# Two-layer token-mixing trunk with a dense FFN and routed experts

A Trainium2 kernel in Tile, and a series of changes to it. Each change is traced through the code, then its result is given.

The kernel runs two mixing layers, a dense FFN after the first and eight routed experts after the second, on 256 tokens held in SBUF as x. Most weights flow through Stream: DMAs on the sync queue fill a ring of 14 raw tiles, pump cuts them into units, get hands a unit to the matmuls and done returns it. In the expert loop each of the 56 chunks forms gate and up products in PSUM, multiplies silu of one by the other into a room.s buffer, transposes that into a room.ah buffer with turn, and accumulates the down product in room.y and room.yx. After an expert's seventh chunk cut_y copies the sums to SBUF and splits them into yh and yl, and combine adds them, weighted by gate, to x. The framework's tracked dependencies order the engines, and pool slots bound how many tiles of one tag are live.

## The inputs

The reference program's inputs, by name, type and shape:

~~~text
x: float32 [1, 256, 1024]
norm1_g: float32 [2, 1024]
w_in: float32 [2, 1024, 1792]
pool_w: float32 [2, 4, 64, 64]
pool_scale: float32 [2, 256]
gm_norm_g: float32 [2, 384]
gm_ws: float32 [2, 4, 128, 128]
gm_b: float32 [2, 4, 128]
conv_dw_w: float32 [2, 31, 384]
conv_dw_b: float32 [2, 384]
conv_ln_g: float32 [2, 384]
conv_ln_b: float32 [2, 384]
conv_pw_w: float32 [2, 384, 384]
conv_pw_b: float32 [2, 384]
w_out: float32 [2, 1024, 1024]
norm2_g: float32 [2, 1024]
ffn_wg: float32 [1, 1024, 2816]
ffn_wu: float32 [1, 1024, 2816]
ffn_wd: float32 [1, 2816, 1024]
moe_router: float32 [1, 1024, 8]
moe_wg: float32 [1, 8, 1024, 3584]
moe_wu: float32 [1, 8, 1024, 3584]
moe_wd: float32 [1, 8, 3584, 1024]
final_g: float32 [1024]
~~~

## The kernel

This version passes the check below. Parts that the changes do not touch are left out, as marked.

~~~python
from collections import deque
from contextlib import ExitStack
import numpy as np
import concourse.bass as bass
import concourse.tile as tile
from concourse import mybir
from concourse._compat import with_exitstack
F32 = mybir.dt.float32
F32R = mybir.dt.float32r
I32 = mybir.dt.int32
AF = mybir.ActivationFunctionType
ALU = mybir.AluOpType
AX = mybir.AxisListType
P = 128
D = 1024
S = 256
NT = 2
DEPTH = 2
KD = D // P
DC = 384
NCT = DC // P
HEADS = 4
HD = DC // HEADS
CW = 31
DPOOL = 256
DFF = 2816
NFC = DFF // 256
E = 8
DFE = 3584
NEC = DFE // 512
EPS = 1e-6
QW = 1024
WINDOWS = (2, 4, 8, 16)
HALO = 16
GROUPS = (("c0", 256), ("c1", 256), ("c2", 256), ("a", DPOOL), ("v", DC), ("u", DC))
LOOKAHEAD = 4
RAW = 2048
NRAW = 14
HALF = 64
QUARTER = 32
CAP = HALF + QUARTER
POOLED = 'vvvppppppvppvvvvppvvpp'
ZQ = 3
NSIDE = 12
FILL = [(11, 0), (4, 0), (1, 0), (21, 0), (0, 0), (0, 0), (18, 7), (0, 13), (0, 3), (11, 13), (1, 0), (0, 0), (0, 0), (0, 0), (3, 0), (6, 0), (99, 99)]
PC_DW = 0
PC_DWB = PC_DW + NCT * CW
PC_LNG = PC_DWB + NCT
PC_LNB = PC_LNG + NCT
PC_PWB = PC_LNB + NCT
PC_PS = PC_PWB + NCT
PC_GMB = PC_PS + 2
PC_N = PC_GMB + HEADS
CC_ID = 0
CC_TRI = CC_ID + P
CC_IOTA = CC_TRI + P
CC_LT = CC_IOTA + P
CC_N = CC_LT + E * E
CM_F = 0
CM_H = CM_F + 4 * P
CM_P = CM_H + 4 * HALO
CM_N = CM_P + 4 * HALO
class Stream:
    def __init__(self, load, split, chunks, slots):
        self.load, self.split = load, split
        self.pieces, self.units = [], []
        for ap, sizes, *more in chunks:
            whole = bool(more and more[0])
            per = more[1] if len(more) > 1 else max(1, RAW // max(sizes))
            at = 0
            for j in range(0, len(sizes), per):
                group = sizes[j:j + per]
                off = 0
                for n in group:
                    self.units.append((len(self.pieces), off, n, off + n == sum(group), whole))
                    off += n
                b, at0 = (ap, at) if len(ap.shape) == 2 else (ap[at // RAW], at % RAW)
                self.pieces.append(b[:, at0:at0 + off])
                at += off
        self.tiles, self.parts, self.slots = {}, {}, deque(slots)
        self.loaded = self.cut = self.used = self.freed = 0
    def mark(self):
        return dict(self.tiles), dict(self.parts), deque(self.slots), self.loaded, self.cut, self.used, self.freed
    def back(self, mark):
        tiles, parts, slots, self.loaded, self.cut, self.used, self.freed = mark
        self.tiles, self.parts, self.slots = dict(tiles), dict(parts), deque(slots)
    def loads(self, upto=None):
        while self.slots and self.loaded < min(len(self.pieces) if upto is None else upto, len(self.pieces)):
            self.tiles[self.loaded] = self.slots.popleft()
            self.load(self.tiles[self.loaded], self.pieces[self.loaded])
            self.loaded += 1
    def release(self, i):
        self.slots.append(self.tiles.pop(i))
        self.loads()
    def pump(self, ahead=LOOKAHEAD, pool=False):
        while self.cut < min(self.freed + ahead, len(self.units)):
            i, off, n, last, whole = self.units[self.cut]
            src = self.tiles[i][:, off:off + n]
            self.parts[self.cut] = src if whole else self.split(src, n, pool)
            self.cut += 1
            if last and not whole:
                self.release(i)
    def get(self):
        self.used += 1
        return self.parts.pop(self.used - 1)
    def done(self, pool=False):
        i, _, _, last, whole = self.units[self.freed]
        self.freed += 1
        if last and whole:
            self.release(i)
        self.pump(pool=pool)
@with_exitstack
def trunk_kernel(ctx, tc, x_in, w_in, w_out, ffn_gu, ffn_d, moe_g, moe_u, moe_d, router,
                 params, gains, gm_gain, gm_wsT, pool_w, conv_pw, consts, pool_m, out):
    nc = tc.nc
    PS = bass.MemoryType.PSUM
    con = ctx.enter_context(tc.tile_pool(name="con", bufs=1))
    raw = ctx.enter_context(tc.tile_pool(name="raw", bufs=1))
    spl = ctx.enter_context(tc.tile_pool(name="spl", bufs=LOOKAHEAD))
    acc = ctx.enter_context(tc.tile_pool(name="acc", bufs=4, space=PS))
    gup = ctx.enter_context(tc.tile_pool(name="gup", bufs=2, space=PS))
    tpp = ctx.enter_context(tc.tile_pool(name="tpp", bufs=2, space=PS))
    wk = ctx.enter_context(tc.tile_pool(name="wk", bufs=2))
    hp = ctx.enter_context(tc.tile_pool(name="hp", bufs=1))
    ctx.enter_context(tc.manual_schedule())
    V, A, G, T = nc.vector, nc.scalar, nc.gpsimd, nc.tensor
    ring = [raw.tile([P, RAW], F32, name="wraw%d" % i) for i in range(NRAW)]
    def load(w, src):
        nc.sync.dma_start(out=w[:, :src.shape[1]], in_=src)
    def split(src, n, pool):
        hi = spl.tile([P, QW], F32R, tag="whi", name="whi")
        lo = spl.tile([P, QW], F32R, tag="wlo", name="wlo")
        A.activation(hi[:, :n], src, AF.Copy)
        (G if pool else V).tensor_tensor(out=lo[:, :n], in0=src, in1=hi[:, :n], op=ALU.subtract)
        return hi, lo
    chunks = []
    for l in range(DEPTH):
        col = 0
        for _, width in GROUPS:
            n = QW // width * width
            chunks.append((w_in[l][:, col * KD:(col + width) * KD], [n] * (width * KD // n), False,
                           RAW // n if l or col > 256 else 1))
            col += width
        for i in range(2):
            chunks.append((w_out[l, i], [QW] * 4, i == 0))
        if l == 0:
            for c in range(NFC + 1):
                if c < NFC:
                    chunks.append((ffn_gu[c], [QW] * 4))
                if c:
                    chunks.append((ffn_d[c - 1], [QW] * 2))
    def expert_chunks(opening):
        ch = []
        last = E * NEC
        for i in range(last + 1):
            per = 1 if i >= last - 1 else 2
            if i < last:
                ch += [(w[i // NEC, i % NEC], [QW] * 4, bool(i) or w is moe_u or not opening, per)
                       for w in (moe_g, moe_u)]
            if i:
                ch.append((moe_d[(i - 1) // NEC, (i - 1) % NEC], [QW] * 3 + [512] * 2 if i == last else [QW] * 4,
                           True, per))
        return ch
    W = Stream(load, split, chunks + expert_chunks(True), ring)
    cst = con.tile([P, CC_N], F32, name="cst")
    A.dma_start(out=cst[:], in_=consts)
    ident = cst[:, CC_ID:CC_ID + P]
    tri = cst[:, CC_TRI:CC_TRI + P]
    iota1 = cst[:, CC_IOTA:CC_IOTA + P]
    x = con.tile([P, NT, D], F32, name="x")
    def load_x(t):
        for hf in range(2):
            nc.sync.dma_start(out=x[:, t, hf * 512:(hf + 1) * 512],
                              in_=x_in[t * P:(t + 1) * P, hf * 512:(hf + 1) * 512])
    par = con.tile([P, DEPTH, PC_N], F32, name="par")
    mh = con.tile([P, 1], F32, name="mh")
    V.memset(mh[:], -0.5)
    one = con.tile([P, 1], F32, name="one")
    V.memset(one[:], 1.0)
    ones = one[:].broadcast_to([P, P])
    rt = con.tile([P, KD, E], F32, name="rt")
    sel = con.tile([P, NT, E], F32, name="sel")
    gate = con.tile([P, NT, E], F32, name="gate")
    pos = con.tile([P, NT, E], F32, name="pos")
    def split_x(ps, hi, lo):
        A.activation(hi, ps, AF.Copy)
        V.tensor_tensor(out=lo, in0=ps, in1=hi, op=ALU.subtract)
    def mm3(ps, xh, xl, wh, wl, start, stop):
        T.matmul(ps, xh, wh, start=start, stop=False)
        T.matmul(ps, xh, wl, start=False, stop=False)
        T.matmul(ps, xl, wh, start=False, stop=stop)
    def mm_unit(ps, xh, xl, w, k0, n, width, last=KD, started=False):
        for kk in range(n):
            sl = slice(kk * width, (kk + 1) * width)
            k = k0 + kk
            mm3(ps, xh[:, k, :], xl[:, k, :], w[0][:, sl], w[1][:, sl],
                k == 0 and not started, k == last - 1)
    def rsqrt(dst, src, scalar1, op0):
        V.tensor_scalar(out=dst, in0=src, scalar1=scalar1, scalar2=EPS, op0=op0, op1=ALU.add)
        G.tensor_tensor(out=dst, in0=dst, in1=mh[:], op=ALU.pow)
    def gain(i):
        g = wk.tile([P, D], F32, tag="gain", name="gain", bufs=2)
        nc.sync.dma_start(out=g[:], in_=gains[i:i + 1, :].broadcast_to([P, D]))
        return g
    def transposes(src, n):
        ps = tpp.tile([P, 4, P], F32, tag="tp", name="tps")
        for j in range(n):
            T.transpose(ps[:, j, :], src[:, j * P:(j + 1) * P], ident)
        return ps
    def rms_start(t, hold=None):
        hs = hold[0][t] if hold else [wk.tile([P, 512], F32, tag="h", name="h", bufs=3) for _ in range(2)]
        return hs, wk.tile([P, 2], F32, tag="ss", name="ss"), hold and hold[1]
    def rms_half(t, hf, state, add=None):
        hs, ss, g = state
        sl = slice(hf * 512, (hf + 1) * 512)
        xs = x[:, t, sl]
        if add is not None:
            V.tensor_tensor(out=xs, in0=add[:], in1=xs, op=ALU.add)
        if g:
            V.tensor_tensor(out=hs[hf][:], in0=xs, in1=g[:, sl], op=ALU.mult)
        A.activation(add[:] if g else hs[hf][:], xs, AF.Square, scale=1.0 / 32.0, accum_out=ss[:, hf:hf + 1])
    def rms_root(state):
        ss = state[1]
        rsqrt(ss[:, 0:1], ss[:, 0:1], ss[:, 1:2], ALU.add)
    def rms_end(t, g, state):
        hs, ss, left = state
        if left:
            return hs, ss
        for hf in range(2):
            sl = slice(hf * 512, (hf + 1) * 512)
            V.scalar_tensor_tensor(out=hs[hf][:], in0=x[:, t, sl], scalar=ss[:, 0:1], in1=g[:, sl],
                                   op0=ALU.mult, op1=ALU.mult)
        return hs
    def rms(t, g, add=None, hold=None):
        state = rms_start(t, hold)
        for hf in range(2):
            rms_half(t, hf, state, add and add[hf])
        rms_root(state)
        return rms_end(t, g, state)
    def across(name, t, shape=(KD, P), dtype=F32R):
        return hp.tile([P, *shape], dtype, tag="%s%d" % (name, t), name=name)
    def flipper():
        hh, hl = [None] * NT, [None] * NT
        def put(t, hs):
            hh[t], hl[t] = across("hh", t), across("hl", t)
            for q in range(2):
                ps = transposes(hs[q], 4)
                split_x(ps[:], hh[t][:, 4 * q:4 * q + 4, :], hl[t][:, 4 * q:4 * q + 4, :])
        return hh, hl, put
    def small_loads(l, mx, stage):
        if stage == 0:
            if l == 0:
                nc.sync.dma_start(out=par[:], in_=params)
            mx.gm_g = mx.pool.tile([P, DC], F32, name="gm_g")
            nc.sync.dma_start(out=mx.gm_g[:], in_=gm_gain[l:l + 1, :].broadcast_to([P, DC]))
            mx.wsT = mx.pool.tile([P, HEADS, P], F32, name="wsT")
            nc.sync.dma_start(out=mx.wsT[:], in_=gm_wsT[l])
        else:
            mx.cm = mx.pool.tile([P, CM_N], F32, name="cm")
            nc.sync.dma_start(out=mx.cm[:], in_=pool_m)
            mx.pbd = mx.pool.tile([P, 2, P], F32, name="pbd")
# ... lines 262 to 267 left out
    def mixing(l, mx, hh, hl, second):
        pool = mx.pool
        tmp = lambda name: wk.tile([P, 512], F32, tag="h", name=name, bufs=3)
        small = lambda name: pool.tile([P, S], F32, tag="th", name=name, bufs=3)
        cb = pool.tile([P, NCT, CW - 1 + S], F32, name="cb")
        mix_f = pool.tile([P, NT, 4, P], F32, name="mixf")
        banks = [gup.tile([P, 2, S], F32, tag="gu", name="ps_conv") for _ in range(2)]
        sums = [banks[c % 2][:, c // 2, :] for c in range(NCT)]
        part = pool.tile([P, S], F32, name="part")
        waiting, side = [], []
        plan = iter(FILL)
        def fill():
            n, m = next(plan)
            for f in side[:m]:
                f()
            del side[:m]
            while n and any(q for _, q in waiting):
                c, q = max(((c, q) for c, q in waiting if q), key=lambda w: (w[0] % 2 != fill.last, len(w[1])))
                fill.last = c % 2
                q.pop(0)()
                n -= 1
        fill.last = None
        turn = [0]
        def done():
            W.done(pool=POOLED[min(turn[0], len(POOLED) - 1)] == "p")
            turn[0] += 1
        def tap(c, k, n):
# ... lines 295 to 297 left out
            if k < n:
                if k == 0:
                    A.activation(part[:], i, AF.Identity, scale=wcol, bias=bias)
                else:
                    pt = pool.tile([P, S], F32, tag="pt", name="pt", bufs=3)
# ... lines 303 to 311 left out
        def conv(c, n=0):
            rest = [lambda k=k: tap(c, k, n) for k in range(n, CW)]
            side.extend(lambda k=k: tap(c, k, n) for k in range(n))
            if n:
                side.append(lambda: waiting.append((c, rest)))
            else:
                waiting.append((c, rest))
        def glu_a(ps):
            pv = ps[:].rearrange("p (t n) -> p t n", t=NT)
            th = small("th")
            tv = th[:].rearrange("p (t n) -> p t n", t=NT)
            A.activation(tv, pv[:, :, P:], AF.Tanh, scale=0.5)
            V.scalar_tensor_tensor(out=tv, in0=tv, scalar=1.0, in1=pv[:, :, :P], op0=ALU.add, op1=ALU.mult)
            return th
        def glu_b(c, th):
            ps = transposes(th, NT)
            A.activation(cb[:, c, CW - 1:], ps[:, :NT, :].rearrange("p t n -> p (t n)"), AF.Copy, scale=0.5)
        def narrow(ps, t):
            return ps[:, t * 256:(t + 1) * 256]
        G.memset(cb[:, :, :CW - 1], 0.0)
        pc = [acc.tile([P, 512], F32, tag="acc", name="ps_c") for _ in range(2)]
# ... lines 333 to 344 left out
        mx.pw = wk.tile([P, NCT, DC], F32, tag="gain", name="pw", bufs=2)
        nc.sync.dma_start(out=mx.pw[:], in_=conv_pw[l])
        ps = acc.tile([P, 512], F32, tag="acc", name="ps_c")
# ... lines 348 to 360 left out
        pa = acc.tile([P, 512], F32, tag="acc", name="ps_a")
# ... lines 362 to 373 left out
        pv = [acc.tile([P, 512], F32, tag="acc", name="ps_v") for _ in range(NT)]
# ... lines 375 to 389 left out
        for t in range(NT):
            v = tmp("vn")[:, :DC]
            ss = pool.tile([P, 1], F32, tag="ssv", name="ssv", bufs=2)
# ... lines 393 to 396 left out
        pu = [acc.tile([P, 512], F32, tag="acc", name="ps_u") for _ in range(NT)]
        pz = [None] * NT
        for q in range(4):
# ... lines 400 to 410 left out
            if q == ZQ:
                for t in range(NT):
                    pz[t] = acc.tile([P, 512], F32, tag="acc", name="ps_z")
# ... lines 414 to 425 left out
        po = [[acc.tile([P, 512], F32, tag="acc", name="ps_o") for _ in range(2)] for _ in range(NT)]
        def out_unit(q, hf):
            u = W.get()
            for t in range(NT):
                for kk in range(2):
                    T.matmul(po[t][hf][:], mix_f[:, t, 2 * q + kk, :], u[:, kk * 512:(kk + 1) * 512],
                             start=(q == 0 and kk == 0), stop=False)
            done()
# ... lines 434 to 452 left out
        def products(t, i):
            mm_unit(po[t][i // 2][:], mix[t][:, 0], mix[t][:, 1], us[i], 2 * (i % 2), 2, 512, started=True, last=4)
        return products, po
    def conv_a(t, cb):
        ps = tpp.tile([P, 4, P], F32, tag="tp", name="ps_ct")
        for c in range(NCT):
            T.transpose(ps[:, c, :], cb[:, c, CW - 1 + t * P:CW - 1 + (t + 1) * P], ident)
        return ps
    def conv_b(ps, mx, tmp):
        st = mx.pool.tile([P, 6], F32, tag="st", name="st", bufs=2)
        mv = mx.pool.tile([P, 2], F32, tag="mv", name="mv", bufs=2)
        pf = ps[:, :NCT, :].rearrange("p c s -> p (c s)")
        V.bn_stats(st[:], pf)
        V.bn_aggr(mv[:], st[:])
        V.tensor_scalar(out=mv[:, 1:2], in0=mv[:, 1:2], scalar1=EPS, scalar2=None, op0=ALU.add)
        G.tensor_tensor(out=mv[:, 1:2], in0=mv[:, 1:2], in1=mh[:], op=ALU.pow)
        xn = tmp("xn")[:, :DC]
        V.tensor_scalar(out=xn, in0=pf, scalar1=mv[:, 0:1], scalar2=mv[:, 1:2],
                        op0=ALU.subtract, op1=ALU.mult)
        return xn
    def conv_c(l, xn, tmp):
        ps = transposes(xn, NCT)
        sT = tmp("sT")[:, :DC]
        for c in range(NCT):
            A.activation(sT[:, c * P:(c + 1) * P], ps[:, c, :], AF.Silu,
                         scale=par[:, l, PC_LNG + c:PC_LNG + c + 1], bias=par[:, l, PC_LNB + c:PC_LNB + c + 1])
        return sT
    def conv_d(l, t, sT, pw, mix):
        ps = tpp.tile([P, 4, P], F32, tag="tp", name="pps")
        for d in range(NCT):
            for c in range(NCT):
                T.matmul(ps[:, d, :], pw[:, c, d * P:(d + 1) * P], sT[:, c * P:(c + 1) * P],
                         start=(c == 0), stop=(c == NCT - 1))
        for d in range(NCT):
            b = par[:, l, PC_PWB + d:PC_PWB + d + 1]
            A.activation(mix[:, 0, 1 + d, :], ps[:, d, :], AF.Identity, bias=b)
            V.scalar_tensor_tensor(out=mix[:, 1, 1 + d, :], in0=ps[:, d, :], scalar=b,
                                   in1=mix[:, 0, 1 + d, :], op0=ALU.add, op1=ALU.subtract)
    def pool_a(t, aS, cm, small):
        ps = tpp.tile([P, 512], F32, tag="tp", name="ps_m")
# ... lines 493 to 506 left out
    def pool_b(l, t, dT, pbd, mix_f):
        ps = tpp.tile([P, 512], F32, tag="tp", name="ps_b")
        for c in range(2):
            T.matmul(ps[:, c * P:(c + 1) * P], pbd[:, c, :], dT[:, c * P:(c + 1) * P], start=True, stop=True)
        for c in range(2):
            sc = par[:, l, PC_PS + c:PC_PS + c + 1]
            A.activation(mix_f[:, t, c, :], ps[:, c * P:(c + 1) * P], AF.Copy, scale=sc)
    def ffn(ff, hh, hl, second, g_next):
        y = []
        def swish(gu):
            s = ff.tile([P, 256], F32, tag="silu", name="silu", bufs=4)
            A.activation(s[:], gu[:, :256], AF.Silu)
            V.tensor_tensor(out=s[:], in0=s[:], in1=gu[:, 256:], op=ALU.mult)
            return s
        def flip_act(s):
            ah = ff.tile([P, 2, P], F32R, tag="ah", name="ah", bufs=4)
            al = ff.tile([P, 2, P], F32R, tag="al", name="al", bufs=4)
            ps = transposes(s, 2)
            split_x(ps[:, :2, :], ah[:], al[:])
            return ah, al
        def down(c, t, j, a, u):
            for hf in range(2):
                sl = slice(hf * 512, (hf + 1) * 512)
                mm3(y[t][hf][:], a[0][:, j, :], a[1][:, j, :], u[0][:, sl], u[1][:, sl],
                    c == 0 and j == 0, c == NFC - 1 and j == 1)
        act = None
        for c in range(NFC):
            if c:
                gu = [gup.tile([P, 512], F32, tag="gu", name="ps_gu") for _ in range(NT)]
            else:
                gu = [acc.tile([P, 512], F32, tag="acc", name="ps_gu0") for _ in range(NT)]
# ... lines 538 to 557 left out
            if c == 0:
                y += [[acc.tile([P, 512], F32, tag="acc", name="ffn_y") for _ in range(2)] for _ in range(NT)]
            if c == NFC - 1:
                break
            if act:
                for j in range(2):
                    u = W.get()
                    for t in range(NT):
                        down(c - 1, t, j, act[t], u)
                    W.done()
            if c:
                act = [flip_act(s[t]) for t in range(NT)]
        last = [flip_act(s[0])]
        us = [W.get() for _ in range(4)]
        def products(t, i):
            if i == 2 and t == 0:
                last.append(flip_act(s[1]))
            down(NFC - 2 + i // 2, t, i % 2, (act if i < 2 else last)[t], us[i])
        return products, y
    def boundary(products, ps, g, put, early, hold=None):
# ... lines 578 to 581 left out
        for i in range(4):
# ... lines 583 to 585 left out
            if i < 2:
                W.done(pool=i == 1)
            if early and i == 2:
                state = rms_start(1, hold)
                rms_half(1, 0, state, ps[1][0])
        if not early:
            state = rms_start(1, hold)
            rms_half(1, 0, state, ps[1][0])
        rms_half(1, 1, state, ps[1][1])
        rms_root(state)
        W.done()
        hs1 = rms_end(1, g, state)
        W.done()
        return hs0, hs1
    lt = cst[:, CC_LT:CC_LT + E * E].rearrange("p (a b) -> p a b", a=E)
    def logits(t, hh, hl, rts):
        ps = acc.tile([P, 512], F32, tag="acc", name="ps_r")
        for k in range(KD):
            T.matmul(ps[:, :2 * E], hh[t][:, k, :], rts[:, k, :], start=(k == 0), stop=False)
            T.matmul(ps[:, :2 * E], hl[t][:, k, :], rts[:, k, :], start=False, stop=(k == KD - 1))
        return ps
    def choose(t, ps, ss, mo):
        L = mo.tile([P, E], F32, tag="L", name="L", bufs=2)
        A.activation(L[:], ps[:, E:2 * E], AF.Copy)
        V.tensor_tensor(out=L[:], in0=ps[:, :E], in1=L[:], op=ALU.add)
        V.tensor_scalar(out=L[:], in0=L[:], scalar1=ss, scalar2=None, op0=ALU.mult)
        La = L[:].unsqueeze(2).broadcast_to([P, E, E])
        Lb = L[:].unsqueeze(1).broadcast_to([P, E, E])
        gt = mo.tile([P, E, E], F32, tag="gt", name="gt")
        eq = mo.tile([P, E, E], F32, tag="eq", name="eq")
# ... lines 616 to 619 left out
        rank = mo.tile([P, E], F32, tag="rank", name="rank", bufs=2)
# ... lines 621 to 623 left out
    def places(t):
        ps = acc.tile([P, 512], F32, tag="acc", name="ps_p")
        T.matmul(ps[:, :E], tri, sel[:, t, :], start=True, stop=(t == 0))
        if t:
            T.matmul(ps[:, :E], ones, sel[:, 0, :], start=False, stop=True)
        V.scalar_tensor_tensor(out=pos[:, t, :], in0=ps[:, :E], scalar=1.0, in1=sel[:, t, :],
                               op0=ALU.add, op1=ALU.mult)
    def weigh_a(t, L, sv, vs):
        V.tensor_tensor(out=sv[:], in0=sel[:, t, :], in1=L[:], op=ALU.mult)
        V.tensor_reduce(out=vs[:], in_=sv[:], axis=AX.X, op=ALU.add)
        V.tensor_scalar(out=vs[:], in0=vs[:], scalar1=-0.5, scalar2=None, op0=ALU.mult)
    def weigh_b(t, L, sv, vs):
        A.activation(sv[:], L[:], AF.Tanh, bias=vs[:])
    def weigh_c(t, sv):
        V.tensor_scalar(out=sv[:], in0=sv[:], scalar1=0.5, scalar2=0.5, op0=ALU.mult, op1=ALU.add)
        V.tensor_tensor(out=gate[:, t, :], in0=sv[:], in1=sel[:, t, :], op=ALU.mult)
    def count(mo):
        ps = acc.tile([P, 512], F32, tag="acc", name="ps_n")
        for t in range(NT):
            T.matmul(ps[:, :E], ones, sel[:, t, :], start=(t == 0), stop=(t == NT - 1))
        many = mo.tile([P, E], I32, name="many")
        V.tensor_scalar(out=many[:], in0=ps[:, :E], scalar1=HALF + 0.5, scalar2=None, op0=ALU.is_gt)
        most = mo.tile([P, 1], F32, name="most")
        V.tensor_reduce(out=most[:], in_=ps[:, :E], axis=AX.X, op=ALU.max)
        mosti = mo.tile([P, 1], I32, name="mosti")
        V.tensor_copy(mosti[:], most[:])
        return many, mosti
    class Room:
        def __init__(self, mo):
            self.Sg = [mo.tile([P, NT, P], F32, name="Sg%d" % i) for i in range(2)]
            self.ST = [mo.tile([P, NT, P], F32R, name="ST%d" % i) for i in range(2)]
            self.s = [mo.tile([P, 3, P], F32, name="silu%d" % i) for i in range(2)]
            self.ah = [mo.tile([P, 3, P], F32, name="eah%d" % i) for i in range(2)]
            self.yl = mo.tile([P, 512], F32R, name="yl")
            self.ys = None
        def take(self):
            if self.ys is None:
                self.xs = [across("hh", i, dtype=F32) for i in range(2)]
                hl = [across("hl", i, (2, 512), F32) for i in range(2)]
                self.ys = [h[:, 0, :] for h in hl]
                self.hx = [h[:, 1, :] for h in hl] + [self.xs[0][:, q:q + 4, :].rearrange("p a b -> p (a b)") for q in (0, 4)]
                for y in self.ys:
                    V.memset(y, 0.0)
                self.tp = [tpp.tile([P, 4, P], F32, tag="tp", name="ps_tp") for _ in range(2)]
                self.gu = [gup.tile([P, 512], F32, tag="gu", name="ps_gu") for _ in range(2)]
                self.gx, self.ux, self.y, self.yx = (acc.tile([P, 512], F32, tag="acc", name=name)
                                                     for name in ("ps_gx", "ps_ux", "ps_y", "ps_yx"))
                for b in (self.gx, self.ux, self.yx):
                    V.memset(b[:, :256], 0.0)
    def experts(room, tok, W, gf, weighing=(), opening=None, counts=None):
        weighing = list(weighing)
        index = {}
        def reach(e):
            if counts:
                index[e] = T.value_load(counts[0][0:1, e:e + 1])
        def extra(e, do):
            if counts:
                with tc.If(index[e] > 0):
                    do()
            else:
                do()
        def gather(e):
            Sg, ST = room.Sg[e % 2], room.ST[e % 2]
            for t in range(NT):
                V.tensor_scalar(out=Sg[:, t, :], in0=iota1, scalar1=pos[:, t, e:e + 1],
                                scalar2=None, op0=ALU.is_equal)
            yield
            xs = room.xs[e % 2]
            for q in range(2):
                ps = room.tp[q]
                for kk in range(4):
                    k = 4 * q + kk
                    for t in range(NT):
                        T.matmul(ps[:, kk, :], tok[:, t, k * P:(k + 1) * P], Sg[:, t, :],
                                 start=(t == 0), stop=(t == NT - 1))
                A.activation(xs[:, 4 * q:4 * q + 2, :], ps[:, :2, :], AF.Copy)
                V.tensor_copy(xs[:, 4 * q + 2:4 * q + 4, :], ps[:, 2:, :])
                yield
            ps = room.tp[0]
            for t in range(NT):
                T.transpose(ps[:, t, :], Sg[:, t, :], ident)
            A.activation(ST[:], ps[:, :NT, :], AF.Copy)
            reach(e)
            yield
        def wide(ps, at, left, right, start, stop):
            for r in range(2):
                T.matmul(ps[HALF * r:HALF * (r + 1), at:at + 256], left, right[:, 256 * r:256 * (r + 1)],
                         start=start, stop=stop, skip_group_check=True)
        def slim(ps, at, left, right, start, stop):
            for r in range(4):
                T.matmul(ps[QUARTER * r:QUARTER * (r + 1), at:at + P], left, right[:, P * r:P * (r + 1)],
                         start=start, stop=stop, skip_group_check=True)
        def up(e, us, ps, form, at):
            xs = room.xs[e % 2]
            for k in range(KD):
                form(ps, 0, xs[:, k, at], us[k // 2][:, k % 2 * 512:(k % 2 + 1) * 512], k == 0, k == KD - 1)
        FIRST, LAST = slice(0, HALF), slice(HALF, HALF + QUARTER)
        def silu(s):
            A.activation(s[:, :2, :].rearrange("p a b -> p (a b)"), room.gu[0][:, :256], AF.Silu)
        def times(s):
            s0 = s[:, :2, :].rearrange("p a b -> p (a b)")
            V.tensor_tensor(out=s0, in0=s0, in1=room.gu[1][:, :256], op=ALU.mult)
        def both(s, have):
            if not have:
                A.activation(s[:, 2, :], room.gx[:, :P], AF.Silu)
            V.tensor_tensor(out=s[:, 2, :], in0=s[:, 2, :], in1=room.ux[:, :P], op=ALU.mult)
        def turn(s, ah):
            tp = room.tp[1]
            for j in range(3):
                T.transpose(tp[:, j, :], s[:, j, :], ident)
            A.activation(ah[:, :1, :], tp[:, :1, :], AF.Copy)
            V.tensor_copy(ah[:, 1:, :], tp[:, 1:3, :])
        def down_first(c, ah, j, hf, w, stop):
            wide(room.y, 256 * hf, ah[:, j % 2, HALF * (j // 2):HALF * (j // 2 + 1)], w,
                 c + j + hf == 0, stop)
        def down_last(c, ah, j, hf, w, stop):
            slim(room.yx, P * hf, ah[:, 2, QUARTER * j:QUARTER * (j + 1)], w, c + j + hf == 0, stop)
        def down(c, ah, us, form):
            for j in range(4):
                for hf in range(2):
                    form(c, ah, j, hf, us[j][:, hf * 512:(hf + 1) * 512], c == NEC - 1 and j == 3)
        def cut_y(hf):
            ys = room.ys[hf]
            for slots, n, m, ps, at in ((FIRST, HALF, 256, room.y, 256 * hf), (LAST, QUARTER, P, room.yx, P * hf)):
                for r in range(P // n):
                    o, i = ys[slots, m * r:m * (r + 1)], ps[n * r:n * (r + 1), at:at + m]
                    if r % 2:
                        A.activation(o, i, AF.Copy)
                    else:
                        V.tensor_copy(o, i)
            yh = wk.tile([P, 512], F32R, tag="h", name="yh", bufs=3)
            yl = room.yl if hf else wk.tile([P, 512], F32R, tag="h", name="yl", bufs=3)
            split_x(ys, yh[:], yl[:])
            return yh, yl
        def combine(e, hf, yh, yl, after=None):
            for t in range(NT):
                ps = room.tp[t]
                pf = ps[:].rearrange("p a b -> p (a b)")
                T.matmul(pf, room.ST[e % 2][:, t, :], yh[:], start=True, stop=False)
                T.matmul(pf, room.ST[e % 2][:, t, :], yl[:], start=False, stop=True)
                xs = x[:, t, hf * 512:(hf + 1) * 512]
                V.scalar_tensor_tensor(out=xs, in0=pf, scalar=gate[:, t, e:e + 1], in1=xs,
                                       op0=ALU.mult, op1=ALU.add)
                if after:
                    after(t, hf, ps)
        coming = gather(0)
        opened = opening(coming) if opening else None
        room.take()
        list(coming)
        pend, late = None, 0
        for e in range(E):
            coming = gather(e + 1) if e + 1 < E else iter(())
            for c in range(NEC):
                odd = (e * NEC + c) % 2
                sc = room.s[odd]
                have = opened and e + c == 0
                gus, slims = [], []
                W.pump(12)
                for i in range(2):
                    if have and i == 0:
                        for t in range(NT):
                            wide(room.gu[0], 0, room.Sg[0][:, t, FIRST], opened[t], t == 0, t == NT - 1)
                        for t in range(NT):
                            slim(room.gx, 0, room.Sg[0][:, t, LAST], opened[t], t == 0, t == NT - 1)
                        A.activation(sc[:, :2, :].rearrange("p a b -> p (a b)"), room.gu[0][:, :256], AF.Copy)
                        A.activation(sc[:, 2, :], room.gx[:, :P], AF.Copy)
                        continue
                    us = [W.get() for _ in range(4)]
                    gus.append(us)
                    up(e, us, room.gu[i], wide, FIRST)
                    slims.append(lambda us=us, i=i: up(e, us, (room.gx, room.ux)[i], slim, LAST))
                    if i == 0:
                        silu(sc)
                        if pend:
                            turn(*pend[2:])
                        if c == 1 and e:
                            for hf in range(2):
                                combine(e - 1, hf, *late[hf])
                times(sc)
                held = 4 * len(gus)
                if pend:
                    us = [W.get() for _ in range(4)]
                    pe, pc, _, ah = pend
                    down(pc, ah, us, down_first)
                    fall = lambda: down(pc, ah, us, down_last)
                    if pe == e:
                        slims.append(fall)
                    else:
                        extra(pe, fall)
                    held += 4
                extra(e, lambda: [f() for f in slims])
                both(sc, have)
                for _ in range(held):
                    W.done()
                if pend and pend[1] == NEC - 1:
                    late = [cut_y(hf) for hf in range(2)]
                if c > 1:
                    next(coming, None)
                if e == 0 and 1 < c < 2 + len(weighing):
                    weighing[c - 2]()
                pend = (e, c, sc, room.ah[odd])
        e, c, sc, ah = pend
        turn(sc, ah)
        W.pump(5)
        us = [W.get() for _ in range(3)]
        for part, form in enumerate((down_first, down_last)):
            def do():
                for j in range(3):
                    for hf in range(2):
                        form(c, ah, j, hf, us[j][:, hf * 512:(hf + 1) * 512], False)
            extra(e, do) if part else do()
        late = []
        for hf in range(2):
            u = W.get()
            down_first(c, ah, 3, hf, u, True)
            extra(e, lambda: down_last(c, ah, 3, hf, u, True))
            late.append(cut_y(hf))
        for _ in range(5):
            W.done()
        states = [(room.hx[2 * t:2 * t + 2], wk.tile([P, 2], F32, tag="ss", name="ss"), None) for t in range(NT)]
        for hf in range(2):
            combine(e, hf, *late[hf], lambda t, hf, ps: rms_half(t, hf, states[t]))
        for t in range(NT):
            rms_root(states[t])
            for hf, h in enumerate(rms_end(t, gf, states[t])):
                nc.sync.dma_start(out=out[t * P:(t + 1) * P, hf * 512:(hf + 1) * 512], in_=h[:])
    load_x(0)
# ... lines 851 to 854 left out
    mix_ctx = tc.tile_pool(name="mx0", bufs=1)
# ... lines 856 to 863 left out
    hs0 = rms(0, g)
    W.pump(1, pool=True)
    put(0, hs0)
    W.pump(2)
    state = rms_start(1)
    for hf in range(2):
        rms_half(1, hf, state)
    rms_root(state)
    W.pump(3)
    hs1 = rms_end(1, g, state)
    W.pump()
    gf = gain(DEPTH)
    products, ps = mixing(0, mx, hh, hl, lambda: put(1, hs1))
    hh, hl, put = flipper()
    hs0, hs1 = boundary(products, ps, gf, put, True)
    mix_ctx.__exit__(None, None, None)
    with tc.tile_pool(name="ff", bufs=2) as ff:
        g = gain(1)
        products, ps = ffn(ff, hh, hl, lambda: put(1, hs1), g)
        nc.sync.dma_start(out=rt[:], in_=router)
        hh, hl, put = flipper()
        hs0, hs1 = boundary(products, ps, g, put, False)
    mix_ctx = tc.tile_pool(name="mx1", bufs=1)
    mx = Mix()
# ... lines 888 to 890 left out
    gf = gain(DEPTH + 1)
    products, ps = mixing(1, mx, hh, hl, lambda: put(1, hs1))
    mix_ctx.__exit__(None, None, None)
    mo = ctx.enter_context(tc.tile_pool(name="mo", bufs=1))
    tok = mo.tile([P, NT, D], F32, name="tok")
    hold = [[tok[:, t, hf * 512:(hf + 1) * 512] for hf in range(2)] for t in range(NT)], gf
    rts = mo.tile([P, KD, 2 * E], F32R, name="rts")
    split_x(rt[:], rts[:, :, :E], rts[:, :, E:])
    Ls, counts = [None] * NT, []
    hh, hl, put = flipper()
    (hs0, ss0), (hs1, ss1) = boundary(products, ps, gf, lambda t, hs: put(t, hs[0]), True, hold=hold)
    gf = gain(2 * DEPTH)
    def opening(coming):
        hs, ss = (hs0, hs1), (ss0[:, 0:1], ss1[:, 0:1])
        def route(t):
            Ls[t] = choose(t, logits(t, hh, hl, rts), ss[t], mo)
        def scale(t):
            for h in hs[t]:
                A.activation(h[:], h[:], AF.Copy, scale=ss[t])
        def counted():
            counts.extend(count(mo))
            next(coming)
        between = {(0, 0): (put, 1, hs1), (0, 1): (scale, 0), (0, 2): (route, 0), (0, 3): (route, 1),
                   (1, 0): (scale, 1), (1, 1): (places, 0), (1, 2): (places, 1), (1, 3): (counted,)}
        us = [W.get() for _ in range(4)]
        s = []
        for t in range(NT):
            ps = gup.tile([P, 512], F32, tag="gu", name="ps_gu0")
            for q in range(4):
                mm_unit(ps[:], hh[t], hl[t], us[q], 2 * q, 2, 512)
                if (t, q) in between:
                    f, *args = between[t, q]
# ... lines 923 to 925 left out
            s.append(wk.tile([P, 512], F32, tag="h", name="s", bufs=3))
            A.activation(s[t][:], ps[:], AF.Silu, scale=ss[t])
        return s
    def weighing():
        sv = [(mo.tile([P, E], F32, name="sv%d" % t), mo.tile([P, 1], F32, name="vs%d" % t)) for t in range(NT)]
        return [lambda: [weigh_a(t, Ls[t], *sv[t]) for t in range(NT)],
                lambda: [weigh_b(t, Ls[t], *sv[t]) for t in range(NT)],
                lambda: [weigh_c(t, sv[t][0]) for t in range(NT)]]
# ... lines 934 to 943 left out
def _kxn(w, kt):
    k, n = w.shape
    return w.reshape(kt, P, n).transpose(1, 0, 2)
def _blocks(w):
    *outer, p, n = w.shape
    return np.moveaxis(w.reshape(*outer, p, n // RAW, RAW), -2, -3)
def _consts():
    c = np.zeros((P, CC_N), np.float32)
    i = np.arange(P)
    c[:, CC_ID:CC_ID + P] = np.eye(P)
    c[:, CC_TRI:CC_TRI + P] = i[:, None] < i[None, :]
    c[:, CC_IOTA:CC_IOTA + P] = i[None, :] + 1
    a = np.arange(E)
    c[:, CC_LT:CC_LT + E * E] = (a[None, :] < a[:, None]).reshape(-1)
    return c
def _pool_matrices():
    c = np.zeros((P, CM_N), np.float32)
    i = np.arange(P)
    d = i[None, :] - i[:, None]
    for g, w in enumerate(WINDOWS):
        inside = (d >= 0) & (d < w)
        c[:, CM_F + g * P:CM_F + (g + 1) * P] = inside / np.float32(w) - (d == 0)
        c[:, CM_H + g * HALO:CM_H + (g + 1) * HALO] = (
            inside / np.minimum(i[None, :] + 1, w).astype(np.float32) - (d == 0))[:, :HALO]
        dp = d[:, :HALO] + P
        c[:, CM_P + g * HALO:CM_P + (g + 1) * HALO] = ((dp >= 0) & (dp < w)) / np.float32(w)
    return c
# ... lines 971 to 1009 left out
def kernel(**inputs):
# ... lines 1011 to 1014 left out
    for name, a in _layout(inputs).items():
        arrays[f"in_{name}_dram"] = a
        args.append(nc.dram_tensor(f"in_{name}_dram", a.shape, mybir.dt.from_np(a.dtype), kind="ExternalInput").ap())
    args.append(nc.dram_tensor("out_0_dram", (S, D), F32, kind="ExternalOutput").ap())
# ... lines 1019 to 1023 left out
~~~

## The check

Each version is built for the chip and then run in the instruction-level simulator with its race detector on. The run must end, and the outputs must be finite and agree with the reference within bounds. A version can fail by a data race (a PSUM bank conflict among them), a semaphore race, a deadlock, NaN or inf, wrong values, a read of memory that it has not written, or a refusal by the build. The simulator fills memory that was never written with NaN and refuses most reads of bytes that still belong to an earlier tile. Tile gives a tile its slot at its first write; tiles of one tag take their slots in the order in which the code first writes them, while other ready work may be reordered; a deadlock over slots is found when the kernel is built.

## Change 1, to the kernel above

~~~diff
--- before.py
+++ after.py
@@ -652,7 +652,7 @@
         def __init__(self, mo):
             self.Sg = [mo.tile([P, NT, P], F32, name="Sg%d" % i) for i in range(2)]
             self.ST = [mo.tile([P, NT, P], F32R, name="ST%d" % i) for i in range(2)]
-            self.s = [mo.tile([P, 3, P], F32, name="silu%d" % i) for i in range(2)]
+            self.s = mo.tile([P, 3, P], F32, name="silu2")
             self.ah = [mo.tile([P, 3, P], F32, name="eah%d" % i) for i in range(2)]
             self.yl = mo.tile([P, 512], F32R, name="yl")
             self.ys = None
@@ -718,19 +718,19 @@
             for k in range(KD):
                 form(ps, 0, xs[:, k, at], us[k // 2][:, k % 2 * 512:(k % 2 + 1) * 512], k == 0, k == KD - 1)
         FIRST, LAST = slice(0, HALF), slice(HALF, HALF + QUARTER)
-        def silu(s):
+        def silu(c):
+            s = room.s
             A.activation(s[:, :2, :].rearrange("p a b -> p (a b)"), room.gu[0][:, :256], AF.Silu)
-        def times(s):
+            A.activation(s[:, 2, :], room.gx[:, :P], AF.Silu)
+        def times():
+            s = room.s
             s0 = s[:, :2, :].rearrange("p a b -> p (a b)")
             V.tensor_tensor(out=s0, in0=s0, in1=room.gu[1][:, :256], op=ALU.mult)
-        def both(s, have):
-            if not have:
-                A.activation(s[:, 2, :], room.gx[:, :P], AF.Silu)
             V.tensor_tensor(out=s[:, 2, :], in0=s[:, 2, :], in1=room.ux[:, :P], op=ALU.mult)
-        def turn(s, ah):
+        def turn(ah):
             tp = room.tp[1]
             for j in range(3):
-                T.transpose(tp[:, j, :], s[:, j, :], ident)
+                T.transpose(tp[:, j, :], room.s[:, j, :], ident)
             A.activation(ah[:, :1, :], tp[:, :1, :], AF.Copy)
             V.tensor_copy(ah[:, 1:, :], tp[:, 1:3, :])
         def down_first(c, ah, j, hf, w, stop):
@@ -738,10 +738,14 @@
                  c + j + hf == 0, stop)
         def down_last(c, ah, j, hf, w, stop):
             slim(room.yx, P * hf, ah[:, 2, QUARTER * j:QUARTER * (j + 1)], w, c + j + hf == 0, stop)
-        def down(c, ah, us, form):
-            for j in range(4):
-                for hf in range(2):
-                    form(c, ah, j, hf, us[j][:, hf * 512:(hf + 1) * 512], c == NEC - 1 and j == 3)
+        def down(e, c, ah, us):
+            for part in range(2):
+                def do():
+                    for j in range(4):
+                        for hf in range(2):
+                            (down_last if part else down_first)(c, ah, j, hf, us[j][:, hf * 512:(hf + 1) * 512],
+                                                                c == NEC - 1 and j == 3)
+                extra(e, do) if part else do()
         def cut_y(hf):
             ys = room.ys[hf]
             for slots, n, m, ps, at in ((FIRST, HALF, 256, room.y, 256 * hf), (LAST, QUARTER, P, room.yx, P * hf)):
@@ -785,45 +789,36 @@
                             wide(room.gu[0], 0, room.Sg[0][:, t, FIRST], opened[t], t == 0, t == NT - 1)
                         for t in range(NT):
                             slim(room.gx, 0, room.Sg[0][:, t, LAST], opened[t], t == 0, t == NT - 1)
-                        A.activation(sc[:, :2, :].rearrange("p a b -> p (a b)"), room.gu[0][:, :256], AF.Copy)
-                        A.activation(sc[:, 2, :], room.gx[:, :P], AF.Copy)
+                        A.activation(room.s[:, :2, :].rearrange("p a b -> p (a b)"), room.gu[0][:, :256], AF.Copy)
+                        A.activation(room.s[:, 2, :], room.gx[:, :P], AF.Copy)
                         continue
                     us = [W.get() for _ in range(4)]
-                    gus.append(us)
                     up(e, us, room.gu[i], wide, FIRST)
-                    slims.append(lambda us=us, i=i: up(e, us, (room.gx, room.ux)[i], slim, LAST))
+                    extra(e, lambda: up(e, us, (room.gx, room.ux)[i], slim, LAST))
+                    for _ in range(4):
+                        W.done()
                     if i == 0:
-                        silu(sc)
-                        if pend:
-                            turn(*pend[2:])
+                        if c == 1 and e + c == 1:
+                            turn(room.ah[0])
+                        silu(c)
                         if c == 1 and e:
                             for hf in range(2):
                                 combine(e - 1, hf, *late[hf])
-                times(sc)
-                held = 4 * len(gus)
+                times()
                 if pend:
                     us = [W.get() for _ in range(4)]
-                    pe, pc, _, ah = pend
-                    down(pc, ah, us, down_first)
-                    fall = lambda: down(pc, ah, us, down_last)
-                    if pe == e:
-                        slims.append(fall)
-                    else:
-                        extra(pe, fall)
-                    held += 4
-                extra(e, lambda: [f() for f in slims])
-                both(sc, have)
-                for _ in range(held):
-                    W.done()
-                if pend and pend[1] == NEC - 1:
-                    late = [cut_y(hf) for hf in range(2)]
+                    down(*pend, us)
+                    for _ in range(4):
+                        W.done()
+                    if pend[1] == NEC - 1:
+                        late = [cut_y(hf) for hf in range(2)]
+                    turn(room.ah[c % 2])
                 if c > 1:
                     next(coming, None)
                 if e == 0 and 1 < c < 2 + len(weighing):
                     weighing[c - 2]()
-                pend = (e, c, sc, room.ah[odd])
-        e, c, sc, ah = pend
-        turn(sc, ah)
+                pend = (e, c, room.ah[c % 2])
+        e, c, ah = pend
         W.pump(5)
         us = [W.get() for _ in range(3)]
         for part, form in enumerate((down_first, down_last)):
~~~

The change replaces the two silu buffers with one room.s, runs each slim product and its W.done directly after the wide one, and calls turn after down. Two things are to be checked: whether turn reads each chunk's room.s before silu overwrites it, chunk 0 included, and whether down finishes with a room.ah buffer before turn refills it, also where c % 2 repeats between experts.

`times()` leaves each chunk's product in room.s. In chunk 0 of expert 0 pend is None, so the `if pend:` block with `turn(room.ah[c % 2])` is skipped and the product stays there. Chunk 1 of expert 0 meets `if c == 1 and e + c == 1:` and calls `turn(room.ah[0])` on the line before `silu(c)`. In the other 55 chunks pend is set, and turn follows times() inside the chunk itself, before the next chunk's silu. Chunk 0 of experts 1 to 7 belongs to these. Every transpose is therefore coded between the product and the overwrite, and tracked dependencies keep that order across engines.

Inside an expert, `down(*pend, us)` reads ah[(c - 1) % 2] and turn then fills ah[c % 2]. NEC is 7, so chunk 6 and the following chunk 0 both name ah[0]. In that chunk 0, down reads ah[0] in both its parts, and only then does turn refill ah[0] for pend to carry on. Chunk 6 of expert 7 is turned into ah[0] before the tail reads it. No refill is coded ahead of a pending read.

Verdict: it passes the check.

Result: the version passed the check.

## Change 2, on top of change 1

~~~diff
--- before.py
+++ after.py
@@ -65,7 +65,7 @@
         self.load, self.split = load, split
         self.pieces, self.units = [], []
         for ap, sizes, *more in chunks:
-            whole = bool(more and more[0])
+            whole = more[0] if more else False
             per = more[1] if len(more) > 1 else max(1, RAW // max(sizes))
             at = 0
             for j in range(0, len(sizes), per):
@@ -778,13 +778,8 @@
         for e in range(E):
             coming = gather(e + 1) if e + 1 < E else iter(())
             for c in range(NEC):
-                odd = (e * NEC + c) % 2
-                sc = room.s[odd]
-                have = opened and e + c == 0
-                gus, slims = [], []
-                W.pump(12)
                 for i in range(2):
-                    if have and i == 0:
+                    if opened and e + c + i == 0:
                         for t in range(NT):
                             wide(room.gu[0], 0, room.Sg[0][:, t, FIRST], opened[t], t == 0, t == NT - 1)
                         for t in range(NT):
~~~

The change drops the unused names and the W.pump(12) at the head of each chunk, folds have into the branch condition, and takes whole without bool. Two things are to be checked: whether the pump inside W.done always leaves the units cut that the next W.get calls pop, and whether the opened branch runs only for the first half of chunk 0 of expert 0, with nothing still reading have, sc or odd.

Each group in the chunk loop is four `W.get()` calls, then four `W.done()` calls before the next get: gate, up, and down when pend is set. done adds one to freed and ends in `self.pump(pool=pool)` with ahead at LOOKAHEAD, 4, so after it cut is at least freed + 4 or the end of the list. The unchanged tail pops five units after `W.pump(5)` with no done between, which needs used to equal freed; since the loop's groups balance, that equality also holds on entry. Each group of four finds its units cut. These units are whole, so cutting only stores a view.

`opened and e + c + i == 0` sums three counters that are never negative, so it holds only with all three at 0. silu, times and turn use room.s directly, pend is `(e, c, room.ah[c % 2])`, and no remaining line of the loop or tail names have, sc, odd, gus or slims. The third field of a chunk, where given, is already a bool, so whole keeps its value.

Verdict: it passes the check.

Result: the version passed the check.

## Change 3, on top of change 2

~~~diff
--- before.py
+++ after.py
@@ -65,7 +65,7 @@
         self.load, self.split = load, split
         self.pieces, self.units = [], []
         for ap, sizes, *more in chunks:
-            whole = more[0] if more else False
+            whole = bool(more and more[0])
             per = more[1] if len(more) > 1 else max(1, RAW // max(sizes))
             at = 0
             for j in range(0, len(sizes), per):
@@ -185,16 +185,18 @@
     def split_x(ps, hi, lo):
         A.activation(hi, ps, AF.Copy)
         V.tensor_tensor(out=lo, in0=ps, in1=hi, op=ALU.subtract)
-    def mm3(ps, xh, xl, wh, wl, start, stop):
-        T.matmul(ps, xh, wh, start=start, stop=False)
-        T.matmul(ps, xh, wl, start=False, stop=False)
-        T.matmul(ps, xl, wh, start=False, stop=stop)
+    def mm3(ps, xh, xl, wh, wl, start, stop, whole=False):
+        n = ps.shape[-1]
+        halves = [slice(i, i + n // 2) for i in (0, n // 2)] if n == 512 and not whole else [slice(0, n)]
+        for x, w, first, last in ((xh, wh, start, False), (xh, wl, False, False), (xl, wh, False, stop)):
+            for i, h in enumerate(halves):
+                T.matmul(ps[:, h], x, w[:, h], start=first and i == 0, stop=last, skip_group_check=len(halves) > 1)
     def mm_unit(ps, xh, xl, w, k0, n, width, last=KD, started=False):
         for kk in range(n):
             sl = slice(kk * width, (kk + 1) * width)
             k = k0 + kk
             mm3(ps, xh[:, k, :], xl[:, k, :], w[0][:, sl], w[1][:, sl],
-                k == 0 and not started, k == last - 1)
+                k == 0 and not started, k == last - 1, started)
     def rsqrt(dst, src, scalar1, op0):
         V.tensor_scalar(out=dst, in0=src, scalar1=scalar1, scalar2=EPS, op0=op0, op1=ALU.add)
         G.tensor_tensor(out=dst, in0=dst, in1=mh[:], op=ALU.pow)
~~~

The change issues each 512-column product of mm3 as two 256-column matmuls unless whole is set, with start only on the first half, and restores bool around whole in Stream. Two things are to be checked: whether the second half's first matmul finds its written-bits clear and overwrites, and whether products with started=True add to the sums that out_unit left in po.

A 512-column fp32 output fills 2 KiB, one bank, on all 128 partitions. For it mm3 issues six matmuls, columns 0 to 255 and then 256 to 511, three times over. Only in the first can `start=first and i == 0` be true. The Trainium skill's page "PSUM — Partial Sum Buffer" states that such a matmul clears the written-bits of the whole bank in the quadrants it writes, and that matmuls complete in program order. The framework keeps two writes to one bank of a tensor in order, so the second matmul finds columns 256 to 511 clear and overwrites them. The other four find bits set and add, as do later k and j steps, which carry no start. Products of 256 or 384 columns keep one slice and their flags.

In mixing, products passes `started=True`, which reaches mm3 as whole, so halves is the single `slice(0, n)`. start is `k == 0 and not started`, which is False. out_unit writes all 512 columns of po[t][hf] and leaves their bits set, so these three matmuls add, with the same operands and flags as in the version it starts from. The bool around whole changes no value.

Verdict: it passes the check.

Result: the version passed the check.

## Change 4, on top of change 2

~~~diff
--- before.py
+++ after.py
@@ -65,7 +65,7 @@
         self.load, self.split = load, split
         self.pieces, self.units = [], []
         for ap, sizes, *more in chunks:
-            whole = more[0] if more else False
+            whole = bool(more and more[0])
             per = more[1] if len(more) > 1 else max(1, RAW // max(sizes))
             at = 0
             for j in range(0, len(sizes), per):
@@ -756,7 +756,7 @@
                     else:
                         V.tensor_copy(o, i)
             yh = wk.tile([P, 512], F32R, tag="h", name="yh", bufs=3)
-            yl = room.yl if hf else wk.tile([P, 512], F32R, tag="h", name="yl", bufs=3)
+            yl = wk.tile([P, 512], F32R, tag="h", name="yl", bufs=3)
             split_x(ys, yh[:], yl[:])
             return yh, yl
         def combine(e, hf, yh, yl, after=None):
~~~

The change takes yl from tag "h" of wk in both cut_y calls instead of using room.yl for the second, and wraps whole in bool. Two things are to be checked: whether the three slots of tag "h" hold every yh and yl that is live until combine reads it, and whether earlier tiles of that tag, such as those in opened, are released before cut_y writes.

`late = [cut_y(hf) for hf in range(2)]` first runs in chunk 0 of expert 1 and makes both calls back to back. Tag "h" of wk is thus first written four times: yh and yl of half 0, then yh and yl of half 1. The readers that end their lives are combine's matmuls, called in chunk 1. bufs is 3, so the subtract in split_x that first writes the second yl finds every slot held.

The tiles in opened are last read by wide and slim in chunk 0 of expert 0, seven chunks earlier, so they hold nothing by then. The second yh cannot go back, because the waiting subtract reads it. The first pair goes back after combine for half 0, whose t = 1 matmul writes room.tp[1]. turn, coded after cut_y, must first copy planes 1 and 2 out of it with `V.tensor_copy(ah[:, 1:, :], tp[:, 1:3, :])`. That copy stands behind the subtract on VectorE, whose instructions `tc.manual_schedule()` keeps in the order written. The subtract waits for combine, combine for the copy, and the copy for the subtract.

Verdict: it deadlocks.

Result: the version deadlocked.

~~~text
DeadlockException: Deadlock detected!
Tile yl_4716 (needed by I-4718, InstTensorTensor from kernel.py::187) is waiting for a slot of tag 'h' of pool 'wk' (bufs=3); all of that tag's slots are held by yh_4705, yh_4715, yl_4706.
If the tiles on a line above must be live at the same time, raise bufs= for their tag or give some of them another tag.
  line 1009, in kernel: with tile.TileContext(nc) as tc:
~~~

## Change 5, to the kernel above

~~~diff
--- before.py
+++ after.py
@@ -774,8 +774,7 @@
         for e in range(E):
             coming = gather(e + 1) if e + 1 < E else iter(())
             for c in range(NEC):
-                odd = (e * NEC + c) % 2
-                sc = room.s[odd]
+                sc = room.s[c % 2]
                 have = opened and e + c == 0
                 gus, slims = [], []
                 W.pump(12)
@@ -821,7 +820,7 @@
                     next(coming, None)
                 if e == 0 and 1 < c < 2 + len(weighing):
                     weighing[c - 2]()
-                pend = (e, c, sc, room.ah[odd])
+                pend = (e, c, sc, room.ah[c % 2])
         e, c, sc, ah = pend
         turn(sc, ah)
         W.pump(5)
~~~

The change picks the room.s and room.ah buffers by c % 2 within an expert instead of by the running chunk number e * NEC + c. Two things are to be checked: whether silu writes a different room.s buffer from the one that turn has still to transpose when a new expert begins, and whether down has finished reading a room.ah buffer before turn refills it there.

NEC is 7, so c runs from 0 to 6 and c % 2 is 0 at both ends. Chunk 6 of an expert leaves room.s[0] and room.ah[0] in pend, and chunk 0 of the next expert sets `sc = room.s[c % 2]`, room.s[0] again. There, at i == 0, `silu(sc)` is coded before `turn(*pend[2:])`. silu overwrites `s[:, :2, :]` with the new expert's gate, and the tracked dependency makes turn's transposes wait for that write. Planes 0 and 1 of chunk 6's product are gone; plane 2 survives, since both runs later.

For room.ah, that turn fills ah[0], and down_first and `extra(pe, fall)` read it in the same chunk. The next refill of ah[0] is coded in chunk 1, after those reads, so this buffer holds.

Every access is ordered and every byte written, so nothing stops the run. At all seven expert changes down_first multiplies chunk 6's down weights by another expert's silu, for slots 0 to 63 and 512 of 3584 features. combine adds those sums to x, and the output is wrong.

Verdict: it gives wrong values.

Result: the version gave wrong values.

~~~text
output 0 (1, 256, 1024): relative error 1.222e-01 (under 2e-2 is asked for); farthest at (0, 56, 812): -1.7410427331924438 for -2.4300951957702637
~~~

## Change 6, on top of change 2

~~~diff
--- before.py
+++ after.py
@@ -65,7 +65,7 @@
         self.load, self.split = load, split
         self.pieces, self.units = [], []
         for ap, sizes, *more in chunks:
-            whole = more[0] if more else False
+            whole = bool(more and more[0])
             per = more[1] if len(more) > 1 else max(1, RAW // max(sizes))
             at = 0
             for j in range(0, len(sizes), per):
@@ -654,7 +654,6 @@
             self.ST = [mo.tile([P, NT, P], F32R, name="ST%d" % i) for i in range(2)]
             self.s = mo.tile([P, 3, P], F32, name="silu2")
             self.ah = [mo.tile([P, 3, P], F32, name="eah%d" % i) for i in range(2)]
-            self.yl = mo.tile([P, 512], F32R, name="yl")
             self.ys = None
         def take(self):
             if self.ys is None:
@@ -756,7 +755,7 @@
                     else:
                         V.tensor_copy(o, i)
             yh = wk.tile([P, 512], F32R, tag="h", name="yh", bufs=3)
-            yl = room.yl if hf else wk.tile([P, 512], F32R, tag="h", name="yl", bufs=3)
+            yl = wk.tile([P, 512], F32R, tag="h", name="yl", bufs=3)
             split_x(ys, yh[:], yl[:])
             return yh, yl
         def combine(e, hf, yh, yl, after=None):
~~~

The change removes the room.yl tile, takes yl from tag "h" of wk in every cut_y call, and wraps whole in bool. Two things are to be checked: whether no code outside cut_y still needs room.yl, and whether the three slots of tag "h" suffice for the yh and yl tiles that two cut_y calls write before combine reads the first of them.

`self.yl` is set in Room's `__init__` and read, in the printed code, only by the cut_y line that is rewritten here, so no other printed line misses the tile. The bool around whole changes no value. What goes is the buffer that the second cut_y call brought from outside tag "h".

In chunk 0 of expert 1 pend[1] is 6, and `late = [cut_y(hf) for hf in range(2)]` first writes yh 0, yl 0, yh 1 and yl 1 in that order: four tiles against bufs=3. The first three take every slot, and the subtract into the second yl waits. It reads yh 1 itself, so that slot stays held. yh 0 and yl 0 return only after combine for half 0, coded in chunk 1, whose t = 1 matmul writes room.tp[1]. Before that, turn at the end of chunk 0 has to copy two planes of tp[1] out on VectorE, whose instructions `tc.manual_schedule()` keeps in the order written. The copy is behind the waiting subtract, so copy, combine, slot and subtract wait on one another in a ring.

Verdict: it deadlocks.

Result: the version deadlocked.

~~~text
DeadlockException: Deadlock detected!
Tile yl_4715 (needed by I-4717, InstTensorTensor from kernel.py::187) is waiting for a slot of tag 'h' of pool 'wk' (bufs=3); all of that tag's slots are held by yh_4704, yh_4714, yl_4705.
If the tiles on a line above must be live at the same time, raise bufs= for their tag or give some of them another tag.
  line 1008, in kernel: with tile.TileContext(nc) as tc:
~~~
